# A change to a kernel

A Trainium2 kernel in raw Bass. Each change is traced through the code before it is run; then its result is given, and at the end why.

## The inputs

From the reference program:

~~~python
D_MODEL = 1024
BATCH = 1
SEQ = 1024
DEPTH = 2
N_META = 16
HEAD_DIM = 64
N_HEADS = D_MODEL // HEAD_DIM
N_A_LAYERS = DEPTH // 2
N_B_LAYERS = DEPTH - N_A_LAYERS
DECAY_LORA = 64
ICLR_LORA = 64
VRES_LORA = 32
Q_BLOCK = 128
NORM_EPS = 1e-6
GN_EPS = 64e-5
A_IN_WIDTH = 4 * D_MODEL + DECAY_LORA + ICLR_LORA
kernel_name = "yoco_rwkv7_fox_hybrid"
_drawn_inputs = setup_inputs
def setup_inputs(seed: int = 0) -> dict:
    key = jax.random.key(seed)
    ks = iter(jax.random.split(key, 40))
    D, H, NA, NB = D_MODEL, N_HEADS, N_A_LAYERS, N_B_LAYERS
    def nrm(shape, scale):
        return scale * jax.random.normal(next(ks), shape, jnp.float32)
    def unif(shape):
        return jax.random.uniform(next(ks), shape, jnp.float32, 0.05, 0.95)
    return {
        "x": nrm((BATCH, SEQ, D), 1.0),
        "meta_tokens": nrm((N_META, D), 1.0),
        "a_norm": 1.0 + nrm((NA, D), 0.1),
        "a_w_in": nrm((NA, D, A_IN_WIDTH), D ** -0.5),
        "a_shift_mu": unif((NA, A_IN_WIDTH)),
        "a_vres_down": nrm((NA - 1, D, VRES_LORA), D ** -0.5),
        "a_vres_mu": unif((NA - 1, VRES_LORA)),
        "a_vres_up": nrm((NA - 1, VRES_LORA, D), VRES_LORA ** -0.5),
        "a_vres_bias": 0.5 + nrm((NA - 1, D), 0.1),
        "a_decay_up": nrm((NA, DECAY_LORA, D), 0.5 * DECAY_LORA ** -0.5),
        "a_decay_bias": -0.5 + nrm((NA, D), 0.5),
        "a_iclr_up": nrm((NA, ICLR_LORA, D), ICLR_LORA ** -0.5),
        "a_iclr_bias": nrm((NA, D), 0.1),
        "a_k_k": 0.85 + nrm((NA, D), 0.05),
        "a_k_a": 1.0 + nrm((NA, D), 0.05),
        "a_r_k": nrm((NA, D), 0.1),
        "a_gn_w": 1.0 + nrm((NA, D), 0.1),
        "a_gn_b": nrm((NA, D), 0.02),
        "a_w_out": nrm((NA, D, D), 0.5 * D ** -0.5),
        "kv_norm": 1.0 + nrm((D,), 0.1),
        "kv_w": nrm((D, 2 * D + H), D ** -0.5),
        "kv_f_bias": 3.0 + nrm((H,), 0.5),
        "k_norm": 1.0 + nrm((HEAD_DIM,), 0.1),
        "b_norm": 1.0 + nrm((NB, D), 0.1),
        "b_w_in": nrm((NB, D, 2 * D), D ** -0.5),
        "b_q_norm": 1.0 + nrm((NB, HEAD_DIM), 0.1),
        "b_w_out": nrm((NB, D, D), 0.5 * D ** -0.5),
    }
def setup_inputs(seed=0):
    import zlib
    import numpy as np
    out = dict(_drawn_inputs(seed))
    spreads = {}
    factors = {'meta_tokens': 3.75,
     'a_decay_up': 3.6,
     'a_iclr_bias': 5.31,
     'a_k_k': 8.0,
     'a_k_a': 4.152,
     'a_gn_b': 8.0,
     'kv_norm': 4.775,
     'kv_f_bias': 2.835,
     'k_norm': 8.0,
     'b_norm': 4.862,
     'b_q_norm': 7.581}
    for name, (base, spread) in spreads.items():
        noise = np.random.default_rng([zlib.crc32(name.encode()), seed]).standard_normal(out[name].shape)
        drawn = base * np.exp(spread * noise) if base else spread * noise
        out[name] = __import__('jax').numpy.asarray(drawn.astype(out[name].dtype))
    for name, factor in factors.items():
        out[name] = (out[name] * factor).astype(out[name].dtype)
    return out
~~~

## The kernel

This version passes the check below. Parts that the changes do not touch are left out, as marked.

~~~python
from contextlib import ExitStack
import numpy as np
import concourse.bass as bass
from concourse import mybir
F32 = mybir.dt.float32
F32R = mybir.dt.float32r
BF16 = mybir.dt.bfloat16
ALU = mybir.AluOpType
ACT = mybir.ActivationFunctionType
AX = mybir.AxisListType
P = 128
D = 1024
# ... lines 13 to 15 left out
HD = 64
H = D // HD
KO = D // P
SEG = 348
TP = 3 * SEG
CH = 64
NT = 9
# ... lines 23 to 31 left out
MASKED = -1e30
SCALE = HD ** -0.5
# ... lines 34 to 41 left out
class Signals:
    def __init__(self, sem):
# ... lines 44 to 52 left out
        self.w_hi = sem("w_hi")
        self.w_half = sem("w_half")
        self.w_lo = sem("w_lo")
        self.proj_done = sem("proj_done")
# ... lines 57 to 66 left out
        self.h_rstd = sem("h_rstd")
        self.xn_mul = sem("xn_mul")
        self.x_hi = sem("x_hi")
        self.x_lo = sem("x_lo")
# ... lines 71 to 143 left out
        self.gn_scaled = sem("gn_scaled")
        self.gn_affine = sem("gn_affine")
        self.out_ready = sem("out_ready")
# ... lines 147 to 152 stand in the diff
        self.xt_loaded1 = sem("xt_loaded1")
        self.h_acc = sem("h_acc")
        self.res_added = sem("res_added")
        self.f_act = sem("f_act")
        self.f_step = sem("f_step")
        self.c_stored = sem("c_stored")
        self.h_stored = sem("h_stored")
        self.setup_b = sem("setup_b")
        self.setup_bp = sem("setup_bp")
        self.b_done = sem("b_done")
        self.b_evac = sem("b_evac")
# ... lines 164 to 195 left out
def build(nc, x, meta, rows, w_in, up, w_out, kv_w, f_bias, b_w_in, b_w_out, ident_d, masks_d, levels_d,
          causal_d, out):
    ctx = ExitStack()
    with ctx:
        def sb(name, shape, dt=F32):
            return ctx.enter_context(nc.sbuf_tensor(name, shape, dt))
        S = Signals(lambda name: ctx.enter_context(nc.semaphore(name)))
# ... lines 203 to 225 left out
        fb_in = sb("fb_in", [P, 1])
        EPS_RMS, EPS_GN, LN_BACK = (cst[:, i:i + 1] for i in range(3))
        xh = sb("xh", [P, KO, TP], F32R)
        xl = sb("xl", [P, KO, TP], F32R)
        wr = sb("wr", [P, 2, KO, P])
        wh = sb("wh", [P, 4, KO, P], F32R)
        wl = sb("wl", [P, 4, KO, P], F32R)
# ... lines 233 to 243 left out
        arena_b = sb("arena_b", [P, ARENA_B])
        chi, clo = (a[:, 2:4, :, :].rearrange("p s k c -> p (s k c)")[:, 0:TP] for a in (wh, wl))
        ps = ctx.enter_context(nc.psum_tensor("ps", [P, 8, 512], F32))
# ... lines 247 to 255 left out
        h_t = carve(KO * TP).rearrange("p (k t) -> p k t", k=KO)
        sq2 = [carve(TP), carve(TP)]
        rstd = carve(TP)
# ... lines 259 to 291 left out
        kb, qb, zb, vb, bsq, brs, zg = (carve_b(TP) for _ in range(7))
        vflat = [carve_b(NT * P).rearrange("p (t x) -> p t x", t=NT) for _ in range(2)]
# ... lines 294 to 296 left out
        mpart = carve_b(3 * KO)
        at[0] = 6 * TP
        f_in = carve_b(TP)
        at[0] += 2 * NT * P
        f_a, f_b = carve_b(TP), carve_b(TP)
# ... lines 302 to 306 left out
        G = [ps[:, 0:3, 0:SEG], ps[:, 3:6, 0:SEG]]
        GO = [ps[:, 1:4, 0:SEG], ps[:, 4:7, 0:SEG]]
        H_SUM = [ps[:, b, 0:SEG] for b in (0, 7, 4)]
        def seg3(a):
            return a.rearrange("p (c t) -> p c t", c=3)
# ... lines 312 to 315 left out
        def piece(c):
            return slice(c * SEG, (c + 1) * SEG)
        def f32(a):
            return a.bitcast(F32)
# ... lines 320 to 322 left out
        PARTS_X = [(0, 4), (4, 7), (7, NT)]
        PART_T = [(TILE_AT[a], TILE_AT[b - 1] + TILE_TOK[b - 1]) for a, b in PARTS_X]
        N_XN = len(PARTS_X) * KO
        N_XL = N_XN // 2
        tmp_x = [sq2[i // 2][:, (i % 2) * TP // 2:(i % 2 + 1) * TP // 2] for i in range(4)]
        N_A = 1
        N_AO = N_A + 4 * KO
        N_F = N_AO + KO
        N_B = N_F + 1
# ... lines 332 to 334 left out
        NU = len(UNITS)
# ... lines 336 to 341 left out
        KSEG = [(t, i, 512 * i, min(512 * i + 512, META + (t + 1) * P)) for t in range(KO)
                for i in range(-(-(META + (t + 1) * P) // 512))]
        NS = len(KSEG)
# ... lines 345 to 356 stand in the diff
            maxima = iter([("smax", 1 - e, i) for i in range(NS)])
            def m(n):
                return [next(maxima) for _ in range(n)]
            fill = [[] for _ in GROUPS]
            if e == 0:
                fill[0] = [("vrow", 1, 0), ("vrow", 1, 1), ("stackk", 1), ("stackq", 1)]
                if more:
                    fill[1] = proj(0, 0)
                    fill[2] = m(2) + proj(0, 1, *m(2))
                    fill[3] = m(2) + proj(0, 2, *m(2))
                    fill[4] = ([("sumsq", 0, i) for i in range(3)] + [("den", 1), ("rsq", 0)] + proj(1, 0, *m(2)) + m(1))
                    fill[5] = m(2) + proj(1, 1, *m(1)) + [("norm", 0)]
# ... lines 369 to 401 left out
            return steps
        def out_banks(m):
            return ps[:, 2 * (m % 4):2 * (m % 4) + 2, :]
# ... lines 405 to 413 stand in the diff
        FIRST_LEVEL, LATE_LEVEL, LAST_LEVEL = 2, 4, 5
        B_SY, B_R, B_P, B_M, B_GA = 0, (1, 2), 3, (4, 5), (6, 7)
        B_P_PAIR = (B_R[1], B_P)
        X_, XT_ = 0, 1
# ... lines 418 to 629 left out
        def _(pool):
# ... lines 631 to 652 left out
            def round_pool(p, s_, steps):
# ... lines 654 to 658 left out
                for st_ in steps:
# ... lines 660 to 692 left out
                    elif kind == "split":
                        j, half = st_[1:]
# ... lines 695 to 730 left out
            pool.wait_ge(S.x_lo, N_XL)
# ... lines 732 to 748 left out
            scale_w(N_F % 2, C_KVN, 16 * (N_F // 2 + 1), H)
            def scale_b(q_, j):
                scale_w((N_B + j) % 2, (C_KVN, C_BN)[j % 2], 32 * q_ + 16 * ((N_B + j) // 2 + 1))
# ... lines 752 to 759 stand in the diff
            pool.wait_ge(S.w_scaled, 4)
            for e in range(2):
                for a in (kb2[e], qb2[e], qc2[e]):
                    pool.memset(f32(a[EXTRA, :]), 1.0).then_inc(S.setup_bp, 1)
            pool.wait_ge(S.setup_bp, 6)
            for e in range(2):
                pool.memset(f32(qc2[e][HD:HD + 1, :]), 0.0).then_inc(S.setup_bp, 1)
# ... lines 767 to 773 stand in the diff
            def store_ob(p, e):
                pool.wait_ge(S.o_gated, 2 * p + e + 2)
                pool.dma_start(ob_scr[p][head(e), :], ob[head(e), :]).then_inc(S.ob_stored, 16)
                pool.wait_ge(S.ob_stored, 16 * (2 * p + e) + 16)
                pool.sem_inc(S.ob_free, 1)
            def low_b(n, slot_hi=None):
                slot = n % 2
                to = slot if slot_hi is None else slot_hi
                pool.wait_ge(S.w_hi, n + 1)
                pool.tensor_tensor(wl[:, to, :, :], wr[:, slot, :, :], f32(wh[:, to, :, :]), ALU.subtract)\
                    .then_inc(S.w_lo, 1)
            scale_b(0, 3)
            scale_b(1, 0)
            for p in range(KO - 1):
# ... lines 788 to 790 left out
                if p == 0:
                    pool.wait_ge(S.w_lo, n + 2)
# ... lines 793 to 808 left out
            pool.wait_ge(S.w_lo, N_BO + 3)
# ... lines 810 to 813 left out
        def _(act):
            def split_hi(slot, loaded, scaled, hi_free, width=P, slot_hi=None):
                if scaled is None:
                    act.wait_ge(W_LOADED[slot], loaded)
                else:
                    act.wait_ge(S.w_scaled, scaled)
                if hi_free is not None:
                    act.wait_ge(S.proj_done, hi_free + AFTER_A)
                act.activation(wh[:, slot if slot_hi is None else slot_hi, :, 0:width], wr[:, slot, :, 0:width], ACT.Copy).then_inc(S.w_hi, 1)
            def normalise():
                for c in range(3):
# ... lines 825 to 832 stand in the diff
                act.wait_ge(W_LOADED[(N_A + j) % 2], 32 * q_ + 16 * ((N_A + j) // 2 + 1))
                if after is not None:
                    act.wait_ge(S.proj_done, after)
                k = slice(4 * half, 4 * half + 4)
                act.activation(wh[:, j, k, :], wr[:, (N_A + j) % 2, k, :], ACT.Copy)\
                    .then_inc(S.w_hi if half else S.w_half, 1)
# ... lines 839 to 845 left out
            for g, (a, b) in enumerate(STATS):
# ... lines 847 to 859 left out
                act.activation(row_stat[:, a:b], row_stat[:, a:b], ACT.Exp, scale=-0.5).then_inc(S.h_rstd, 1)
# ... lines 861 to 887 left out
            def round_act_a(p, s_, steps):
# ... lines 889 to 892 left out
                begin = isinstance(F, int) and F == 0
# ... lines 894 to 908 left out
                for st_ in steps:
# ... lines 910 to 975 left out
                    elif kind == "rsqrt":
                        norm, group = "kks" in kinds, "gn2" in kinds
# ... lines 978 to 1022 left out
                    elif kind == "mm":
# ... lines 1024 to 1029 left out
                        act.activation(y_t[:, m0:m0 + 2 * P].rearrange("p (j c t) -> p j c t", j=2, c=2), got[:, :, :, 2, :],
                                       ACT.Copy).then_inc(S.y0_ready, 1)
# ... lines 1032 to 1055 left out
            for m in range(KO):
                n = N_AO + m + 2
                if m < KO - 2:
# ... lines 1059 to 1065 stand in the diff
                if m >= 3:
                    act.wait_ge(S.h_acc, m - 2)
                if m < KO - 1:
                    act.activation(sq2[m % 2] if m else rstd, h_t[:, m, :], ACT.Square).then_inc(S.h_sq, 1)
            for c in range(3):
                act.wait_ge(S.res_added, KO + c)
                act.activation(sq2[(KO - 1) % 2][:, piece(c)], h_t[:, KO - 1, piece(c)], ACT.Square).then_inc(S.h_sq, 1)
            normalise()
            def split_b(p, j):
                act.wait_ge(S.w_scaled, 4 * p + 6 + j)
# ... lines 1076 to 1082 stand in the diff
            def round_act(p, steps, c_next):
                first = p < 0
                for st_ in steps:
                    kind = st_[0]
                    if kind == "bsplit":
                        n = N_BO + st_[1]
                        split_hi(n % 2, 16 * (n // 2 + 1), None, None, slot_hi=st_[1])
                    elif kind == "wsplit":
                        if p == KO - 1:
                            act.wait_ge(W_LOADED[(N_BO + 1) % 2], 16 * ((N_BO + 1) // 2 + 1))
                            act.wait_ge(S.b_done, NCH * KO - 2)
                            act.activation(wh[:, (N_BO + 1) % 2, :, :], wr[:, (N_BO + 1) % 2, :, :], ACT.Copy)\
                                .then_inc(S.w_hi, 1)
                        else:
                            split_b(p + 1, 0)
                    elif kind == "orow":
                        if st_[1] == 0:
                            act.wait_ge(S.b_done, NCH * KO - 2)
                        split_row(3, st_[1])
                    elif kind == "proj":
                        j, i, half = st_[1:]
# ... lines 1104 to 1110 stand in the diff
                            continue
                        act.wait_ge(S.b_done, n_ + 1)
                        if i == 0 and not first:
                            if j < 2:
# ... lines 1115 to 1121 stand in the diff
                            square(p, j)
                    elif kind == "square":
                        square(p, 1)
                    elif kind == "sumsq":
                        j, i = st_[1:]
                        local = (L_SK, L_SQ)[j] + i
                        n_ = chunk(p, local)
# ... lines 1129 to 1135 stand in the diff
                        if n_ >= 0:
                            act.wait_ge(S.pv_read, 2 * n_ + 2)
                            act.activation(den[head(st_[1]), :], den[head(st_[1]), :], ACT.Ln).then_inc(S.d_ln, 1)
                            if ("rsq", 1 - st_[1]) not in steps:
                                act.wait_ge(S.d_ln, n_ + 1)
# ... lines 1141 to 1154 stand in the diff
                        act.wait_ge(S.b_evac, chunk(p, (L_SK, L_SQ)[j]) + 3)
                        act.activation(brs, brs, ACT.Exp, scale=-0.5).then_inc(S.hn_rstd, 1)
                        n_ = 2 * p - 1 + j
                        if ("den", 1 - j) in steps and n_ >= 0:
                            act.wait_ge(S.d_ln, n_ + 1)
                            act.activation(den[head(1 - j), :], den[head(1 - j), :], ACT.Exp, scale=-1.0)\
                                .then_inc(S.d_recip, 1)
                    elif kind == "stackk":
                        e = st_[1]
                        q_ = p + 1 - e
                        d = slice(e * HD, (e + 1) * HD)
# ... lines 1166 to 1168 left out
                        act.dma_start(f32(kb2[e][HD + 1:HD + 3, :]), c_next[e]).then_inc(C_ROWS[e], 16)
                        act.wait_ge(S.hn_full, 2 * q_ + 1)
                        act.activation(ka[e][d, :], kb[d, :], ACT.Copy).then_inc(S.st_hi, 1)
                    elif kind == "stackq":
# ... lines 1173 to 1176 left out
                        act.activation(qa[e][d, :], qb[d, :], ACT.Copy).then_inc(S.st_hi, 1)
                    elif kind == "vrow":
                        e, i = st_[1:]
                        local = (L_VROW0, L_VROW1)[e] + i
                        act.wait_ge(S.b_done, chunk(p, local) + 1)
# ... lines 1182 to 1184 left out
                        bank = ps[:, B_G[local % 2], :]
# ... lines 1186 to 1203 left out
                    elif kind == "scores":
                        e, g = st_[1:]
                        for i, w in enumerate(GROUPS[g]):
                            n_k, q0, n_q, _, _ = unit(w)
                            n_ = NU * (2 * p + e) + w
# ... lines 1209 to 1211 left out
                            act.activation(pt[n_ % 4][0:n_k, 0:n_q], ps[0:n_k, B_ST[i], 0:n_q], ACT.Exp,
                                           scale=SCALE).then_inc(S.p_exp, 1)
                    elif kind == "weighted":
# ... lines 1215 to 1217 left out
                        if kt == 4 * qb_ + 4:
# ... lines 1219 to 1224 left out
                            act.activation(den[b, c], ps[o, B_PV[qb_], :], ACT.Copy).then_inc(S.pv_read, 1)
# ... lines 1226 to 1234 left out
            for m in range(KO):
                n = N_BO + m + 4
                if m + 4 < KO:
                    split_hi(n % 2, 16 * (n // 2 + 1), None, N_B + m + 1, slot_hi=m)
# ... lines 1239 to 1241 left out
                act.activation(fo[m % 2].rearrange("p (b t) c -> p b (t c)", b=2), out_banks(m), ACT.Copy)\
                    .then_inc(S.fin_evac, 1)
        @block.vector
        def _(dve):
            def split_lo(slot, n, width=P, raw=None):
                dve.wait_ge(S.w_hi, n + 1)
# ... lines 1248 to 1258 stand in the diff
                    dve.tensor_tensor(sq2[k % 2], h_t[:, k, :], rstd, ALU.mult).then_inc(S.xn_mul, 1)
                lo(KO - 2)
                lo(KO - 1)
# ... lines 1262 to 1265 left out
            def x_normed(i):
# ... lines 1267 to 1271 left out
                elif i >= 4:
                    dve.wait_ge(S.x_lo, (i - 4) // 2 + 1)
                dve.scalar_tensor_tensor(tmp_x[i % 4][:, 0:t1 - t0], h_t[:, k, t0:t1], param(C_AN + k),
                                         ps[:, 4 + c, 0:t1 - t0], ALU.mult, ALU.mult).then_inc(S.xn_mul, 1)
            def x_low(i):
                (t0, t1), k = PART_T[i // KO], i % KO
                dve.wait_ge(S.x_hi, i + 1)
                dve.tensor_tensor(xl[:, k, t0:t1], tmp_x[i % 4][:, 0:t1 - t0], f32(xh[:, k, t0:t1]), ALU.subtract)\
                    .then_inc(S.x_lo, 1)
# ... lines 1281 to 1374 left out
            def round_dve_a(p, s_, steps):
# ... lines 1376 to 1378 left out
                begin = isinstance(F, int) and F == 0
# ... lines 1380 to 1392 left out
                for st_ in steps:
# ... lines 1394 to 1510 left out
                    elif kind == "x":
# ... lines 1512 to 1520 left out
                        else:
                            got = x_banks[:, xt_cols(0, nb)].rearrange("p (x t) -> p x t", t=CH)
                            for c, hc in enumerate(HALVES):
                                hs = HALVES[1 - c]
                                add = dve.tensor_tensor(xs[hc, X_, 0:nb, :], got[hs], xs[hs, XT_, 0:nb, :], ALU.add)
# ... lines 1526 to 1589 left out
            for m in range(KO):
                dve.wait_ge(S.proj_done, AFTER_A + N_AO + m + 1)
                dve.wait_ge(XT_LOADED[m % 2], 16 * (m // 2 + 1))
                if m == KO - 1:
                    for c in range(3):
                        h_c = h_t[:, m, piece(c)]
                        dve.scalar_tensor_tensor(h_c, GO[(N_AO + m) % 2][:, c, :], 0.5, h_c, ALU.mult, ALU.add)\
                            .then_inc(S.res_added, 1)
                    continue
                dve.scalar_tensor_tensor(seg3(h_t[:, m, :]), GO[(N_AO + m) % 2], 0.5, seg3(h_t[:, m, :]), ALU.mult,
                                         ALU.add)\
                    .then_inc(S.res_added, 1)
                if m + 2 < KO:
                    split_lo((N_AO + m) % 2, N_AO + m + 2)
                if m:
                    dve.wait_ge(S.h_sq, NT + m + 1)
# ... lines 1606 to 1623 stand in the diff
                    kind = st_[0]
                    if kind == "wsplit":
                        if p == KO - 1:
                            dve.wait_ge(S.w_lo, N_BO + 2)
                            split_lo((N_BO + 1) % 2, N_BO + 1)
                    elif kind == "orow":
# ... lines 1630 to 1653 stand in the diff
                        dve.scalar_tensor_tensor((kb, qb)[j], (kb, qb)[j], param((C_KN, C_QN)[j]), brs, ALU.mult,
                                                 ALU.mult).then_inc(S.hn_full, 1)
                    elif kind == "stackk":
                        e = st_[1]
                        q_ = p + 1 - e
                        d, o = slice(e * HD, (e + 1) * HD), slice((1 - e) * HD, (2 - e) * HD)
                        dve.wait_ge(S.st_hi, 4 * q_ + 2 * e + 1)
                        dve.tensor_tensor(ka[e][o, :], kb[d, :], f32(ka[e][d, :]), ALU.subtract).then_inc(S.stacked, 1)
                        dve.tensor_copy(kb2[e][0:HD, :], f32(ka[e][d, :])).then_inc(S.stacked, 1)
                    elif kind == "stackq":
# ... lines 1664 to 1667 left out
                        dve.tensor_copy(qc2[e][0:HD, :], f32(qa[e][d, :])).then_inc(S.stacked, 1)
# ... lines 1669 to 1671 left out
                    elif kind == "gate":
                        dve.wait_ge(S.bz_tanh, p + 1)
                        dve.scalar_tensor_tensor(zg, zg, 1.0, zb, ALU.add, ALU.mult).then_inc(S.bz_gate, 1)
# ... lines 1675 to 1696 left out
                    elif kind == "gated":
                        b, q_ = head(st_[1]), p - st_[1]
                        n_ = 2 * q_ + st_[1]
# ... lines 1700 to 1724 left out
        def _(pe):
# ... lines 1726 to 1740 left out
            def spread(c):
                a, b = PARTS_X[c]
                pe.wait_ge(S.x_diag, 4 if c == 0 else NT)
                for t in range(a, b):
                    n, t0 = TILE_TOK[t], TILE_AT[t] - TILE_AT[a]
                    mm = pe.matmul(ps[:, 4 + c, t0:t0 + n], all_ones[0:n, :], diag[t][0:n, 0:n], start=True, stop=True,
                                   skip_group_check=True)
# ... lines 1748 to 1776 left out
            def round_pe_a(p, s_, steps):
# ... lines 1778 to 1783 left out
                begin = isinstance(F, int) and F == 0
# ... lines 1785 to 1845 left out
                def n1_block(block):
                    x, xs = block[0], xs2[s_ % 2]
                    for hc in HALVES:
                        mm = pe.matmul(ps[hc, B_P, p_cols(x)], xs[hc, X_, x, :], xs[hc, XT_, x, :], start=True, stop=True,
                                       skip_group_check=True)
# ... lines 1851 to 1891 left out
                def wu_block(block):
                    x, j, e = block
                    xs, rows_l = xs2[late[1] % 2], rows2[late[1] % 2]
                    for hc in HALVES:
# ... lines 1896 to 1898 left out
                        else:
                            mm = pe.matmul(ps[hc, B_R[1], x * P:(x + 1) * P], xs[hc, X_, x, :],
                                           rows_l[hc, j, R_A:R_Q + 1:R_Q, head(e)], start=True, stop=True,
                                           skip_group_check=True)
                    return mm
                merged = has_early and has_late
                for st_ in steps:
# ... lines 1906 to 1948 left out
                    elif kind == "amat":
# ... lines 1950 to 1959 left out
                        for a, src in enumerate((b_t, k_t)):
                            for i, (j, u) in enumerate(these):
                                for c, hc in enumerate(HALVES):
                                    l0, c0 = local_cols(u).start + c * CH, u * P + c * CH
                                    o = slice((4 * i + 2 * a) * CH, (4 * i + 2 * a + 2) * CH)
                                    for e in range(2):
                                        mm = pe.matmul(ps[hc, a_banks(st_[1])[e], o], src[head(e), l0:l0 + CH],
                                                       ar[head(e), :, c0:c0 + CH], start=True, stop=True,
                                                       skip_group_check=True)
                        mm.then_inc(S.a_done, 1)
                        if st_[1] == (1, 2):
# ... lines 1971 to 1976 left out
                            for j, u in tiles(s_):
                                for c, hc in enumerate(HALVES):
                                    l0, c0 = local_cols(u).start + c * CH, u * P + c * CH
                                    for e in range(2):
                                        mm = pe.matmul(ps[hc, B_R[e], p_cols(j)], ar[head(e), 0, c0:c0 + CH],
                                                       b_t[head(e), l0:l0 + CH], start=True, stop=True,
                                                       skip_group_check=True)
                            mm.then_inc(S.n_done, 1)
                    elif kind == "tr":
# ... lines 1986 to 1992 left out
                        for i, (j, u) in enumerate(these):
# ... lines 1994 to 1996 left out
                            pe.matmul(ps[:, B_R[i], R_V * P:(R_V + 1) * P], v_t[:, lc], centre, start=True, stop=True,
                                      skip_group_check=True).then_inc(S.tr_done, 1)
# ... lines 1999 to 2100 left out
                    elif kind == "mm":
# ... lines 2102 to 2108 left out
                        if su == 0:
                            h1 = HALVES[1]
                            for e in range(2):
# ... lines 2112 to 2114 left out
                                for a, pairs in enumerate((y0, n_0)):
                                    o = slice(META_AT + a * CH, META_AT + (a + 1) * CH)
                                    for i, (lhs, rhs) in enumerate(pairs):
                                        pe.matmul(ps[head(e), B_P, o], lhs, rhs, start=(i == 0), stop=(i == 1),
                                                  skip_group_check=True)
# ... lines 2120 to 2205 left out
            pe.wait_ge(S.x_lo, N_XL + KO)
            for n in (N_AO, N_AO + 1):
                products(GO[n % 2], n % 2, channels=[KO - 1]).then_inc(S.proj_done, 1)
            for m in range(2, KO):
                n = N_AO + m
                pe.wait_ge(S.w_lo, n + 2)
                if m >= 2:
                    pe.wait_ge(S.res_added, m - 1)
                products(GO[n % 2], n % 2).then_inc(S.proj_done, 1)
            pe.wait_ge(S.res_added, KO - 1)
            pe.wait_ge(S.h_acc, KO - 2)
            for c in range(3):
                pe.matmul(H_SUM[c], all_ones[:, :], rstd[:, piece(c)], start=True, stop=False)
            for c in range(3):
                pe.wait_ge(S.h_sq, NT + KO + c)
                pe.matmul(H_SUM[c], all_ones[:, :], sq2[(KO - 1) % 2][:, piece(c)], start=False, stop=True)\
                    .then_inc(S.h_sumsq, 1)
            pe.wait_ge(S.w_lo, N_B + 2)
# ... lines 2224 to 2243 stand in the diff
                    kind = st_[0]
                    if first and st_[0:2] == ("proj", 0):
                        continue
# ... lines 2247 to 2254 stand in the diff
                        if i == 0 and st_[3] == 0:
                            pe.wait_ge(S.w_lo, 4 * p + 4 + N_B + j + 2)
                        t = slice(i * SEG, (i + 1) * SEG)
                        half = st_[3]
                        for k in range(4 * half, 4 * half + 4):
                            pe.matmul(bank[:, 0:SEG], wh[:, slot, k, :], xh[:, k, t], start=(k == 0), stop=False)
                            pe.matmul(bank[:, 0:SEG], wl[:, slot, k, :], xh[:, k, t], start=False, stop=False)
                            mm = pe.matmul(bank[:, 0:SEG], wh[:, slot, k, :], xl[:, k, t], start=False,
                                           stop=(k == KO - 1))
                        if half:
                            mm.then_inc(S.b_done, 1)
                    elif kind == "sumsq":
                        if i == 0:
                            pe.wait_ge(S.hn_sq, 2 * p + 3 + j)
                            if not first and j == 0:
                                pe.wait_ge(S.smax, NS * (2 * p + 1) + M_FIRST)
# ... lines 2271 to 2283 stand in the diff
                            mm = pe.transpose(bank[0:n_k, c0:c0 + HD], vb[d, t * P:t * P + n_k], ident[d, d])
                        mm.then_inc(S.b_done, 1)
                    elif kind == "smax":
# ... lines 2287 to 2290 left out
                        bank = ps[:, B_SM[i % 2], :]
# ... lines 2292 to 2298 left out
                        if e == 0 and i == 0:
                            pe.wait_ge(S.b_evac, chunk(p, L_SQ) + 2)
                        elif e == 1 and i == M_FIRST and p < KO - 1:
                            pe.wait_ge(S.b_evac, chunk(p, L_SK) + 2)
# ... lines 2303 to 2348 left out
                    elif kind == "weighted":
                        e, g = st_[1:]
                        for w in GROUPS[g]:
                            qb_, kt = UNITS[w]
                            n_k, q0, n_q, _, _ = unit(w)
                            n_ = NU * (2 * p + e) + w
# ... lines 2355 to 2360 left out
                            pe.matmul(ps[:, B_PV[qb_], q0 - 512 * qb_:512], vflat[e][0:n_k, kt, :],
                                      pt[n_ % 4][0:n_k, 0:n_q], start=(kt == 0), stop=(kt == 4 * qb_ + 4),
                                      skip_group_check=True).then_inc(S.pv_done, 1)
# ... lines 2364 to 2435 left out
~~~

## The check

Each version is built for the chip and then run in the instruction-level simulator with its race detector on. The run must end, and the outputs must be finite and agree with the reference within bounds. A version can fail by a data race, a semaphore race, a deadlock, NaN or inf, wrong values, a read of memory that it has not written, or a refusal by the build. The simulator fills memory that was never written with NaN and refuses most reads of bytes that still belong to an earlier tile. The race detector takes semaphore waits and drains, with what follows from them, as order. Queue order serves between TensorE's matmuls and transposes, except in the row-tile case below; on another engine it does not order a compute instruction's write after an earlier compute instruction's read, whatever the distance. It also counts as data races, when nothing orders them, two engines on one PSUM bank and 32-partition quadrant, reads included; two matmuls from different row tiles of one tiling mode into one bank and quadrant; and two Pool instructions in which different Q7 cores both read or both write the same 16 partitions, the cores being counted from each operand's start partition. A wait on an engine's compute instruction covers its earlier compute instructions. Most reads of SBUF or PSUM bytes last written under another tensor's name are refused, padding included.

## Change 1, to the kernel above

~~~diff
--- before.py
+++ after.py
@@ -147,6 +147,8 @@
         self.out_stored = sem("out_stored")
         self.out_free = sem("out_free")
         self.y_hi = sem("y_hi")
+        self.n_part = sem("n_part")
+        self.hi_part = sem("hi_part")
         self.o_loaded0 = sem("o_loaded0")
         self.o_loaded1 = sem("o_loaded1")
         self.xt_loaded0 = sem("xt_loaded0")
@@ -345,12 +347,21 @@
         L_VROW1, L_K, L_SK, L_Q, L_SQ, L_V, L_VROW0, L_Z = 0, 2, 5, 8, 11, 14, 17, 19
         NCH = 22
         B_G, B_SM, B_ST, B_PV = (0, 1), (2, 3), (4, 5), (6, 7)
+        FIRST_CHUNKS = [L_K, L_K + 1, L_K + 2, L_Q, L_SK, L_SK + 1, L_SK + 2, L_Q + 1, L_Q + 2, L_V, L_SQ, L_SQ + 1,
+                        L_SQ + 2, L_V + 1, L_V + 2, L_VROW0, L_VROW0 + 1, L_Z, L_Z + 1, L_Z + 2]
+        def proj_bank(p, j, i):
+            if p < 0 and j < 3:
+                return ((0, 1, 2), (B_G[0], B_G[1], B_G[0]), (B_ST[0], B_G[1], B_G[0]))[j][i]
+            return B_G[((L_K, L_Q, L_V, L_Z)[j] + i) % 2]
         def chunk(p, local):
+            if p < 0:
+                return FIRST_CHUNKS.index(local)
             return NCH * p + NCH - 2 + local
         GROUPS = [(0, 1), (2, 3), (4,), (5, 6), (7, 8), (9, 10), (11, 12), (13,)]
-        def sumsq_bank(i, n_):
-            return B_SM[i] if i < 2 else B_G[n_ % 2]
+        def sumsq_bank(p, i, n_):
+            return B_SM[i] if i < 2 else B_ST[1] if p < 0 else B_G[n_ % 2]
         M_FIRST = 8
+        F_SLOT, F_LOW = 2, 32
         def proj(j, i, *between):
             return [("proj", j, i, 0), *between, ("proj", j, i, 1)]
         def order(e, more):
@@ -405,9 +416,9 @@
         def first_round():
             def of(j):
                 return sum([proj(j, i) for i in range(3)], [])
-            return (of(0) + [("sumsq", 0, i) for i in range(3)] + [("rsq", 0), ("norm", 0)] + proj(1, 0)
-                    + [("forget",)] + proj(1, 1) + proj(1, 2) + [("forgotten",)] + [("sumsq", 1, i) for i in range(3)] + [("rsq", 1), ("norm", 1)]
-                    + [("stackk", 0)] + proj(2, 0) + proj(2, 1) + [("stackq", 0)] + proj(2, 2)
+            return (of(0) + [("forget",)] + proj(1, 0) + [("sumsq", 0, i) for i in range(3)] + [("rsq", 0), ("norm", 0)]
+                    + proj(1, 1) + proj(1, 2) + [("forgotten",)] + proj(2, 0) + [("sumsq", 1, i) for i in range(3)]
+                    + [("rsq", 1), ("norm", 1), ("stackk", 0)] + proj(2, 1) + [("stackq", 0)] + proj(2, 2)
                     + [("vrow", 0, i) for i in range(2)]
                     + [("smax", 0, i) for i in range(5)] + of(3)
                     + [("smax", 0, i) for i in range(5, NS)] + [("maxrow", 0)])
@@ -752,8 +763,9 @@
             scale_b(0, 0)
             pool.wait_ge(S.res_added, KO + 2)
             pool.dma_start(xt_scr, h_t.rearrange("p k t -> p (k t)")).then_inc(S.h_stored, 16)
+            pool.wait_ge(S.x_lo, N_XL + KO + 4)
+            scale_b(0, 1)
             pool.wait_ge(S.x_lo, N_XL + 2 * KO - 2)
-            scale_b(0, 1)
             scale_b(0, 2)
             pool.wait_ge(S.h_stored, 16)
             pool.wait_ge(S.x_lo, N_XL + 2 * KO)
@@ -767,7 +779,7 @@
             pool.wait_ge(S.setup_bp, 8)
             pool.wait_ge(S.f_act, 4)
             pool.dma_start(c_scr[:, 0, :], f32(chi[0:H, :])).then_inc(S.c_stored, 16)
-            pool.wait_ge(S.f_step, 6)
+            pool.wait_ge(S.f_step, 7)
             pool.dma_start(c_scr[:, 1, :], f32(clo[0:H, :])).then_inc(S.c_stored, 16)
             pool.wait_ge(S.c_stored, 32)
             pool.sem_inc(S.ob_free, 1)
@@ -825,8 +837,14 @@
                     act.wait_ge(S.h_sumsq, len(PARTS_X) + c + 1)
                     act.activation(rstd[:, piece(c)], H_SUM[c], ACT.Ln, scale=1.0 / D, bias=EPS_RMS).then_inc(S.h_ln, 1)
                 act.wait_ge(S.h_ln, 5)
-                act.activation(rstd, rstd, ACT.Exp, scale=-0.5).then_inc(S.h_rstd, 1)
-                for k in range(KO):
+                for c in range(3):
+                    act.activation(rstd[:, piece(c)], rstd[:, piece(c)], ACT.Exp, scale=-0.5).then_inc(S.h_rstd, 1)
+                for c in range(2):
+                    act.wait_ge(S.n_part, c + 1)
+                    act.activation(xh[:, 0, piece(c)], sq2[0][:, piece(c)], ACT.Copy).then_inc(S.hi_part, 1)
+                act.wait_ge(S.xn_mul, N_XN + 1)
+                act.activation(xh[:, 0, piece(2)], sq2[0][:, piece(2)], ACT.Copy).then_inc(S.x_hi, 1)
+                for k in range(1, KO):
                     act.wait_ge(S.xn_mul, N_XN + k + 1)
                     act.activation(xh[:, k, :], sq2[k % 2], ACT.Copy).then_inc(S.x_hi, 1)
             def split_a(q_, j, half, after):
@@ -1059,7 +1077,7 @@
                     split_hi(n % 2, 16 * (n // 2 + 1), None, n - 1)
                 if m == KO - 1:
                     act.preload_act_table_set("natural_log")
-                    split_hi(N_F % 2, None, 1, N_F - 1, H)
+                    split_hi(N_F % 2, None, 1, N_F - 1, H, slot_hi=F_SLOT)
                     split_hi(N_B % 2, None, 2, N_F)
                 else:
                     act.wait_ge(S.res_added, m + 1)
@@ -1076,7 +1094,7 @@
                 act.wait_ge(S.b_done, NCH * p + (15, 20, 25, 31)[j])
                 act.activation(wh[:, (N_B + j) % 2, :, :], wr[:, (N_B + j) % 2, :, :], ACT.Copy).then_inc(S.w_hi, 1)
             def square(p, j):
-                act.wait_ge(S.b_evac, chunk(p, (L_K, L_Q)[j]) + 3)
+                act.wait_ge(S.b_evac, chunk(p, (L_K, L_Q)[j] + 2) + 1)
                 if j:
                     act.wait_ge(S.b_done, chunk(p, L_SK) + 3)
                 act.activation(bsq, (kb, qb)[j], ACT.Square).then_inc(S.hn_sq, 1)
@@ -1104,7 +1122,7 @@
                         n_ = chunk(p, (L_K, L_Q, L_V, L_Z)[j] + i)
                         if i == 0 and j < 3 and half == 0:
                             if first and j == 0:
-                                split_hi((N_B + 1) % 2, None, 3, N_B)
+                                split_hi((N_B + 1) % 2, None, 3, N_F - 1)
                             else:
                                 split_b(p, j + 1)
                         if half == 0:
@@ -1115,7 +1133,7 @@
                                 act.wait_ge(S.stacked, 10 * p + (6, 10)[j])
                             elif j == 3:
                                 act.wait_ge(S.bz_gate, p + 1)
-                        bank = i if first and j == 0 else B_G[(i + (L_K, L_Q, L_V, L_Z)[j]) % 2]
+                        bank = proj_bank(p, j, i)
                         act.activation((kb, qb, vb, zb)[j][:, i * SEG:(i + 1) * SEG], ps[:, bank, 0:SEG],
                                        ACT.Copy).then_inc(S.b_evac, 1)
                         if i == 2 and (j == 0 or j == 1 and first):
@@ -1129,7 +1147,7 @@
                         act.wait_ge(S.b_done, n_ + 1)
                         if i == 0 and not (first and j == 0):
                             act.wait_ge(S.hn_full, 2 * p + 2 + j)
-                        act.activation(brs[:, i * SEG:(i + 1) * SEG], ps[:, sumsq_bank(i, local), 0:SEG], ACT.Ln,
+                        act.activation(brs[:, i * SEG:(i + 1) * SEG], ps[:, sumsq_bank(p, i, local), 0:SEG], ACT.Ln,
                                        scale=1.0 / HD, bias=EPS_RMS).then_inc(S.b_evac, 1)
                     elif kind == "den":
                         n_ = 2 * (p - st_[1]) + st_[1]
@@ -1141,14 +1159,14 @@
                                 act.activation(den[head(st_[1]), :], den[head(st_[1]), :], ACT.Exp, scale=-1.0)\
                                     .then_inc(S.d_recip, 1)
                     elif kind == "forget":
-                        act.wait_ge(S.f_step, 1)
+                        act.wait_ge(S.f_step, 2)
                         act.activation(f_a[0:H, :], f_in[0:H, :], ACT.Abs).then_inc(S.f_act, 1)
                         act.wait_ge(S.f_act, 1)
                         act.activation(f_a[0:H, :], f_a[0:H, :], ACT.Exp, scale=-1.0).then_inc(S.f_act, 1)
                         act.wait_ge(S.f_act, 2)
                         act.activation(f_a[0:H, :], f_a[0:H, :], ACT.Ln, bias=1.0).then_inc(S.f_act, 1)
                     elif kind == "forgotten":
-                        act.wait_ge(S.f_step, 5)
+                        act.wait_ge(S.f_step, 6)
                         act.activation(chi[0:H, :], f_b[0:H, :], ACT.Copy).then_inc(S.f_act, 1)
                     elif kind == "rsq":
                         j = st_[1]
@@ -1248,11 +1266,14 @@
                 dve.tensor_tensor(wl[:, slot, :, 0:width], wr[:, slot if raw is None else raw, :, 0:width],
                                   f32(wh[:, slot, :, 0:width]), ALU.subtract).then_inc(S.w_lo, 1)
             def normalise():
-                dve.wait_ge(S.h_rstd, 3)
+                for c in range(3):
+                    dve.wait_ge(S.h_rstd, 3 + c)
+                    dve.tensor_tensor(sq2[0][:, piece(c)], h_t[:, 0, piece(c)], rstd[:, piece(c)], ALU.mult)\
+                        .then_inc(S.n_part if c < 2 else S.xn_mul, 1)
                 def lo(k):
                     dve.wait_ge(S.x_hi, N_XN + KO + k + 1)
                     dve.tensor_tensor(xl[:, k, :], sq2[k % 2], f32(xh[:, k, :]), ALU.subtract).then_inc(S.x_lo, 1)
-                for k in range(KO):
+                for k in range(1, KO):
                     if k >= 2:
                         lo(k - 2)
                         dve.wait_ge(S.x_lo, N_XL + KO + k - 1)
@@ -1606,18 +1627,18 @@
                     if m > 1:
                         dve.wait_ge(S.h_acc, m - 1)
                     dve.tensor_tensor(rstd, rstd, sq2[m % 2], ALU.add).then_inc(S.h_acc, 1)
-            split_lo(N_F % 2, N_F, H)
+            dve.wait_ge(S.w_hi, N_F + 1)
+            dve.tensor_tensor(wh[:, F_SLOT, :, F_LOW:F_LOW + H], wr[:, N_F % 2, :, 0:H], f32(wh[:, F_SLOT, :, 0:H]),
+                              ALU.subtract).then_inc(S.w_lo, 1)
             split_lo(N_B % 2, N_B)
             normalise()
+            split_lo((N_B + 1) % 2, N_B + 1)
             dve.wait_ge(S.x_lo, N_XL + 2 * KO)
             dve.wait_ge(S.proj_done, AFTER_A + N_F + 1)
             g = G[N_F % 2]
-            dve.tensor_scalar(seg3(f_in[0:H, :]), g[0:H], fb_in[0:H, :], None, ALU.add).then_inc(S.f_step, 1)
-            dve.memset(vflat[0][:, :, HD:], 1.0).then_inc(S.setup_b, 1)
-            dve.memset(vflat[1][:, :, 0:HD], 1.0).then_inc(S.setup_b, 1)
-            dve.memset(f_b[0:H, :], 1.0).then_inc(S.setup_b, 1)
-            dve.memset(mpart, MASKED).then_inc(S.setup_b, 1)
-            dve.wait_ge(S.setup_b, 4)
+            dve.tensor_copy(seg3(f_a[0:H, :]), g[F_LOW:F_LOW + H]).then_inc(S.f_step, 1)
+            dve.wait_ge(S.f_step, 1)
+            dve.scalar_tensor_tensor(seg3(f_in[0:H, :]), g[0:H], fb_in[0:H, :], seg3(f_a[0:H, :]), ALU.add, ALU.add)                .then_inc(S.f_step, 1)
             dve.sem_inc(S.o_gated, 1)
             def round_dve(p, steps):
                 for st_ in steps:
@@ -1630,24 +1651,29 @@
                         split_row(3, st_[1])
                     elif kind == "proj":
                         j, i, half = st_[1:]
-                        if p < 0 and i == 0 and j < 3 and half == 0:
+                        if p < 0 and i == 0 and 0 < j < 3 and half == 0:
                             split_lo((N_B + j + 1) % 2, 4 * p + 4 + N_B + j + 1)
                     elif kind == "forget":
-                        dve.wait_ge(S.f_step, 1)
+                        dve.wait_ge(S.f_step, 2)
                         dve.wait_ge(S.f_act, 1)
                         dve.tensor_scalar(f_in[0:H, :], f_in[0:H, :], 0.0, None, ALU.min).then_inc(S.f_step, 1)
-                        dve.wait_ge(S.f_step, 2)
+                        dve.memset(vflat[0][:, :, HD:], 1.0).then_inc(S.setup_b, 1)
+                        dve.memset(vflat[1][:, :, 0:HD], 1.0).then_inc(S.setup_b, 1)
+                        dve.memset(f_b[0:H, :], 1.0).then_inc(S.setup_b, 1)
+                        dve.memset(mpart, MASKED).then_inc(S.setup_b, 1)
+                        dve.wait_ge(S.setup_b, 4)
+                        dve.wait_ge(S.f_step, 3)
                         dve.wait_ge(S.f_act, 3)
                         dve.tensor_tensor(f_in[0:H, :], f_in[0:H, :], f_a[0:H, :], ALU.subtract).then_inc(S.f_step, 1)
-                        dve.wait_ge(S.f_step, 3)
+                        dve.wait_ge(S.f_step, 4)
                         dve.wait_ge(S.setup_b, 3)
                         dve.tensor_tensor_scan(f_a[0:H, :], f_b[0:H, :], f_in[0:H, :], 0.0, ALU.mult, ALU.add).then_inc(S.f_step, 1)
-                        dve.wait_ge(S.f_step, 4)
+                        dve.wait_ge(S.f_step, 5)
                         dve.tensor_scalar(f_b[0:H, :], f_a[0:H, :], -1.0 / SCALE, None, ALU.mult).then_inc(S.f_step, 1)
                     elif kind == "forgotten":
                         dve.wait_ge(S.f_act, 4)
                         dve.tensor_tensor(clo[0:H, :], f_b[0:H, :], f32(chi[0:H, :]), ALU.subtract).then_inc(S.f_step, 1)
-                        dve.wait_ge(S.f_step, 6)
+                        dve.wait_ge(S.f_step, 7)
                     elif kind == "norm":
                         j = st_[1]
                         dve.wait_ge(S.hn_rstd, 2 * p + 3 + j)
@@ -2224,20 +2250,27 @@
             pe.wait_ge(S.h_ln, 5)
             for k in range(KO):
                 first, last = k == 0, k == KO - 1
-                for w, a in ((wh, xh), (wl, xh), (wh, xl)):
-                    begin, end = first and w is wh and a is xh, last and a is xl
-                    if begin:
-                        pe.wait_ge(S.x_hi, N_XN + KO + 1)
-                    elif a is xl or not first and w is wh:
-                        pe.wait_ge(S.x_lo, N_XL + KO + k + 1)
-                    for i in range(3):
-                        mm = pe.matmul(G[N_F % 2][0:H, i, :], w[:, N_F % 2, k, 0:H], a[:, k, piece(i)], start=begin, stop=end)
-                    if end:
-                        mm.then_inc(S.proj_done, 1)
-                    for i in range(3):
-                        mm = pe.matmul(G[0][:, i, :], w[:, N_B % 2, k, :], a[:, k, piece(i)], start=begin, stop=end)
-                        if end:
-                            mm.then_inc(S.b_done, 1)
+                w_f, w_k, w_kl = wh[:, F_SLOT, k, 0:F_LOW + H], wh[:, N_B % 2, k, :], wl[:, N_B % 2, k, :]
+                for i in range(3):
+                    if first and i < 2:
+                        pe.wait_ge(S.hi_part, i + 1)
+                    elif i == 0 or first:
+                        pe.wait_ge(S.x_hi, N_XN + KO + k + 1)
+                    pe.matmul(G[N_F % 2][0:F_LOW + H, i, :], w_f, xh[:, k, piece(i)], start=first, stop=last,
+                              skip_group_check=True)
+                    pe.matmul(G[0][:, i, :], w_k, xh[:, k, piece(i)], start=first, stop=False)
+                for i in range(3):
+                    pe.matmul(G[0][:, i, :], w_kl, xh[:, k, piece(i)], start=False, stop=False)
+                pe.wait_ge(S.x_lo, N_XL + KO + k + 1)
+                for i in range(3):
+                    mm = pe.matmul(G[N_F % 2][0:H, i, :], w_f[:, 0:H], xl[:, k, piece(i)], start=False, stop=last,
+                                   skip_group_check=True)
+                if last:
+                    mm.then_inc(S.proj_done, 1)
+                for i in range(3):
+                    mm = pe.matmul(G[0][:, i, :], w_k, xl[:, k, piece(i)], start=False, stop=last)
+                    if last:
+                        mm.then_inc(S.b_done, 1)
             def round_pe(p, steps):
                 first = p < 0
                 for st_ in steps:
@@ -2247,8 +2280,13 @@
                     if kind in ("proj", "sumsq", "vrow"):
                         j, i = st_[1:3]
                         local = {"proj": (L_K, L_Q, L_V, L_Z), "sumsq": (L_SK, L_SQ), "vrow": (L_VROW0, L_VROW1)}[kind][j] + i
-                        bank = ps[:, sumsq_bank(i, local) if kind == "sumsq" else B_G[local % 2], :]
-                        if kind == "vrow" or kind == "proj" and st_[3] == 0 and (i or j not in (1, 2)):
+                        bank = ps[:, sumsq_bank(p, i, local) if kind == "sumsq" else proj_bank(p, j, i) if kind == "proj"
+                                  else B_G[local % 2], :]
+                        if first and kind == "proj" and j < 3:
+                            before = {(1, 0): L_K, (1, 1): L_K + 1, (1, 2): L_Q, (2, 1): L_Q + 1, (2, 2): L_Q + 2}
+                            if st_[3] == 0 and (j, i) in before:
+                                pe.wait_ge(S.b_evac, chunk(p, before[j, i]) + 1)
+                        elif kind == "vrow" or kind == "proj" and st_[3] == 0 and (i or j not in (1, 2)):
                             pe.wait_ge(S.b_evac, chunk(p, local) - 1)
                     if kind == "proj":
                         slot = (N_B + j) % 2
@@ -2271,13 +2309,13 @@
                             elif not first:
                                 pe.wait_ge(S.m_row, 4 * p + 4)
                             elif j == 0:
-                                pe.wait_ge(S.f_step, 1)
+                                pe.wait_ge(S.f_step, 2)
                         pe.matmul(bank[:, 0:SEG], head_ones[:, :], bsq[:, i * SEG:(i + 1) * SEG], start=True, stop=True)\
                             .then_inc(S.b_done, 1)
                     elif kind == "vrow":
                         d = slice(j * HD, (j + 1) * HD)
                         if i == 0:
-                            pe.wait_ge(S.b_evac, chunk(p - j, L_V) + 3)
+                            pe.wait_ge(S.b_evac, chunk(p - j, L_V + 2) + 1)
                         pe.sem_inc(S.begun, 1)
                         for t in range(7) if i == 0 else range(7, NT):
                             n_k, c0 = min(P, T - t * P), (t - 7 * i) * HD
~~~

### Trace

1. Hunks in order.
 - New semaphores `n_part`, `hi_part`.
 - `FIRST_CHUNKS`, `proj_bank`, `chunk` for p < 0, `sumsq_bank(p, i, n_)`, `F_SLOT = 2`, `F_LOW = 32`.
 - `first_round` is reordered.
 - Pool: `scale_b(0, 1)` comes earlier; the store of clo waits `f_step` 7.
 - ACT `normalise`: Exp in three pieces, the k = 0 copy in three pieces.
 - ACT: F weights go to wh slot 2; the `square` wait is respelled; the split of N_B+1 waits N_F-1; banks come from `proj_bank`; `f_step` waits shift.
 - DVE: pieces for k = 0; F low part into wh slot 2 columns 32:48; early `split_lo` of N_B+1; two-step `f_in`; memsets moved into "forget".
 - PE: the F and K products are rewritten; new bank waits; `f_step` 2; the `vrow` wait is respelled.

2. Chunk numbering. L_K..+2 give 0, 1, 2; L_Q 3; L_SK 4, 5, 6; L_Q+1, +2 give 7, 8; L_V 9; L_SQ 10, 11, 12; L_V+1, +2 give 13, 14; vrow 15, 16; Z 17, 18, 19. The new `first_round` runs of(0), proj(1,0), sumsq 0, proj(1,1), proj(1,2), proj(2,0), sumsq 1, proj(2,1), proj(2,2), vrow, Z. Each `b_done` and `b_evac` count thus matches its chunk. There are 20 entries, and round 0 starts with chunk(0, 0) = 20. The vrow of e = 1 in round 0 calls chunk(-1, 16) + 1 = 15, which is V's last evacuation.

3. Could a bank in the first round be overwritten before it is read? K sits in banks 0, 1, 2.
 - proj(1,0), bank 0, waits `b_evac` 1, which is K0 read.
 - proj(1,1), bank 1, waits 2.
 - proj(1,2), bank 0, waits chunk(L_Q)+1 = 4.
 - proj(2,1), bank 1, waits 8.
 - proj(2,2), bank 0, waits 9.
 - proj(2,0), bank 4, has no `b_evac` wait of its own. Bank 4 held the F output, read by two DVE instructions. PE passed `pe.wait_ge(S.f_step, 2)` at sumsq(0,0), which covers both.

4. Sumsq banks are 2, 3, 5. Bank 2 held K2: `hn_sq` 1 follows ACT's wait for `b_evac` 3. Banks 3 and 5 held F: `f_step` 2. For sumsq 1, `hn_sq` 2 follows `b_evac` 9, which includes the reads of chunks 4..6. `bsq` is rewritten only after `b_done` 7, the last sumsq 0 read. `rsq` waits 7 and 13, matching.

5. Later users of these banks. vrow (chunks 15, 16) uses banks 1 and 0 and first waits `b_evac` 15, so V1 in bank 1 and V2 in bank 0 are read. Z0 in bank 1 waits 16, Z1 in bank 0 waits 17. smax's chunk(-1, L_SQ)+2 = 12 covers chunks 10 and 11 in banks 2 and 3. Scores in banks 4 and 5 come after PE's wait for 15. Round 0 vrow in bank 0 waits 19, and Z1 is chunk 18.

6. Piecewise normalise. `h_rstd` stood at 2 before (the old wait was 3), so pieces give 3, 4, 5 and DVE waits 3+c. DVE overwrites sq2[0]: its earlier own read for `h_acc` 6 is ordered through PE's `h_acc` wait, `h_sumsq`, and ACT. ACT waits `n_part` 1, 2, then `xn_mul` N_XN+1, and gives `x_hi` once for k = 0. `lo(0)` waits N_XN+KO+1, which covers the earlier `hi_part` copies on the same engine, and DVE's own pieces follow through ACT. k = 1 reads all of rstd after `h_rstd` 5. k = 2 overwrites sq2[0] after `lo(0)` is waited for. k = 7 follows the same pattern.

7. PE for k = 0 waits `hi_part` 1, 2 and then `x_hi` N_XN+KO+1; for k = 3 and 7 it waits at i == 0 for N_XN+KO+k+1, before any xh read. The xl products wait `x_lo` N_XL+KO+k+1. All counts are reachable: ACT and DVE need nothing from these products in `normalise`. H_SUM banks 0, 7, 4 are released by `h_ln` 5, and the last GO reads by `h_sq`, which follows `res_added` KO+2.

8. Is the 48-wide F operand fully written? `w_f` covers columns 0:48 of slot 2. ACT writes 0:16, DVE 32:48. Columns 16:32 hold layer A weights from `wh[:, j, k, :]` with j = 2: finite, same tensor name, and they land in PSUM partitions 16:32, which nobody reads. The old readers of slot 2 ended before `proj_done` N_F-1. The low part is ordered by `pe.wait_ge(S.w_lo, N_B + 2)`.

9. Accumulation. The PSUM skill page says a starting matmul clears the bank over the quadrants it writes. The 48-partition write starts quadrants 0 and 1; the 16-partition xl product then adds into 0:16. Partitions 0:16 get hi·xh + hi·xl, partitions 32:48 get lo·xh, so the three product terms are complete. Both calls skip the group check, so stop on the first of the k = 7 pair does not matter. K's groups in banks 0..2 are separate.

10. The DVE combine: `tensor_copy` from PSUM 32:48 to f_a, quadrant-aligned starts, then f_in = g + bias + f_a with one PSUM input, which is legal. The wait for `f_step` 1 sits between. ACT's write of f_a waits 2. The chain then gives 3 (min), 4 (subtract), 5 (scan), 6 (scale), 7 (clo); ACT waits 2 and 6, Pool 7. chi lies over wh slot 2, but it is written after `f_step` 6, later than F's matmuls.

11. Weight slots. Splitting N_B+1 into wh[1] needs n = 39 finished: `proj_done` 40+AFTER_A says so, and F no longer uses that slot. wl[1] is written by DVE after `w_hi` N_B+2 and after its own waits on the output projections. Pool's `scale_b(0, 1)` gives `w_scaled` 3 and needs only four lows and a load whose wr slot is freed by F's low part. PE's proj(1,0) waits `w_lo` N_B+3. `split_b(-1, 2)` waits `b_done` 3 (K done), and `split_b(-1, 3)` waits 9 (Q done, chunk 8). The loads' own waits are left out.

12. Could the new order deadlock? ACT's proj(2,0) waits `w_scaled` 5. Pool reaches it after `f_act` 4 and `f_step` 7, both given in "forgotten", which precedes proj(2,0) on ACT and DVE. ACT "forget" follows K's evacuation; DVE "forget" waits only on ACT's. DVE's split for j = 1 comes after "forget" on both engines. PE's proj(2,0) needs `w_lo` N_B+4, given in proj(1,0). No cycle appears.

13. Moved memsets. f_b and the vflat ones are ready before the scan by `setup_b` 4. vflat is first filled in vrow and mpart first used in smax, both after "forget" in each queue's order. `o_gated` now rises before them; its readers are partly left out, but the den and ob users in print come after `f_step` 6 or 7. Whether a hidden reader leaned on the old order cannot be seen.

14. Weighing: banks, counts and slots all close in print. The riskiest new access is V's first product in bank 4 without its own `b_evac` wait, closed by `pe.wait_ge(S.f_step, 2)` at sumsq(0,0). The residual risk is in the hidden waits on `setup_b` and `o_gated`. The forecast is a pass.

Verdict before the run: it passes the check (chance of passing: 83 in 100).

### Result

The version passed the check. It also gave the right result on a Trainium2 chip.

## Why change 1 passed

A near version failed with a data race:

~~~text
RaceCondition: Single-core race (core 0)
READ(arena_b) without proper synchronization with prior op WRITE(arena_b) which is Activation instruction #987, but this READ is only synchronized with Activation instructions through #985.
Prior Instruction I-3987 : ACT Activation wait:S[b_done]>=15 out=[dt.float32@arena_b_set+3828:[[13848, 128], [1, 348]]] in=[dt.float32@ps_set:[[4096, 128], [1, 348]], 0, 1, 0] func=ActivationFunctionType.Copy  update:S[b_evac]++1
[cut]
~~~

From that version to this one:

~~~diff
--- before.py
+++ after.py
@@ -2316,5 +2316,5 @@
                         d = slice(j * HD, (j + 1) * HD)
                         if i == 0:
-                            pe.wait_ge(S.b_evac, chunk(p - j, L_V) + 3)
+                            pe.wait_ge(S.b_evac, chunk(p - j, L_V + 2) + 1)
                         pe.sem_inc(S.begun, 1)
                         for t in range(7) if i == 0 else range(7, NT):
~~~

The place most easily broken is the first round's read of `vb` by the vrow transposes. The new `FIRST_CHUNKS` scatters V's chunks: `L_V` is index 9, but `L_V + 1` and `L_V + 2` are 13 and 14, because sumsq 1 (10 to 12) now runs between them. Adding 3 to V's first index therefore no longer covers V.

The near version waited `chunk(p - j, L_V) + 3`, which is 12 for p = -1, j = 0. PE's bank wait, `chunk(p, local) - 1` with chunk 15, adds `b_evac` 14, which covers V1 (chunk 13) but not V2. The i = 0 transposes take t = 0 to 6, columns up to 896, and so read V2's piece from 696 on.

The message matches. I-3987 is an ACT copy of 348 columns from PSUM that waits `S[b_done]>=15`, so it is chunk 14, V2. The read was ordered only through #985, likely V1's copy. The message prints no reader, but only the vrow wait differs.

The passing line, `chunk(p - j, L_V + 2) + 1`, gives 15 and orders all three copies. Where `p - j` is 0 or more both spellings agree, since `chunk` is linear there; round 0's vrow of e = 1 still calls `chunk(-1, ...)`, but its bank wait for `b_evac` 19 already covers V. The rule comes from the checker and the code: a semaphore wait on an engine's compute instructions covers the increments it counts and that engine's earlier compute instructions, not its later ones, and PE is another engine. The simulator pass and the separately reported chip run both hold for this version.

The trace in hindsight. The forecast was right. Step 5 decided it, with step 2's numbering: vrow "first waits `b_evac` 15", which is exactly the count the near version lacked. Step 5 used it for banks 0 and 1 and did not spell out the read of `vb`; step 2 does name 15 as V's last evacuation. Step 14 ranked V's first product in bank 4 as the riskiest access; that one is closed by `f_step` 2, but no shown run leaves that wait out. Steps 11 and 13 rested on left-out load waits and readers of `setup_b` and `o_gated`; the pass settles those doubts for the simulator's check, and the chip run gave the right result.

To carry over. When a change reorders work that a counting semaphore numbers, recompute every wait written as first index plus a count. It holds only while the group's increments stay consecutive, so the wait should be checked against the last member's own index.
